# A change to a kernel

A Trainium2 kernel in Tile. Each change is traced through the code before it is run; then its result is given, and at the end why.

## The inputs

From the reference program:

~~~python
D_MODEL = 1024
BATCH = 1
SEQ = 1024
DEPTH = 2
DEC_BATCH = 8
DEC_SEQ = 8
PAST_LEN = 1024
PAGE_SIZE = 128
CONV_DIM = D_MODEL // 2
CONV_WIDTH = 31
SB_HEADS = 8
SB_HEAD_DIM = 64
SB_DIM = SB_HEADS * SB_HEAD_DIM
SB_BIAS_INIT = -6.0
Q_BLOCK = 128
SC_DIM = D_MODEL // 2
SC_WIDTH = 3
POOL_DIM = D_MODEL // 2
POOL_WINDOWS = (2, 4, 8, 16)
POOL_GROUP = POOL_DIM // len(POOL_WINDOWS)
POOL_MAX = max(POOL_WINDOWS)
FFN_DIM = ((-(-8 * D_MODEL // 3) + 255) // 256) * 256
N_EVEN = (DEPTH + 1) // 2
N_ODD = DEPTH // 2
EPS = 1e-6
kernel_name = "hybrid_conformer_stickbreak_shortconv_pool_decode_step"
~~~

The reference program's inputs, by name, type and shape:

~~~text
x_prompt: float32 [1, 1024, 1024]
x_sample: float32 [8, 8, 1024]
cache_k: float32 [1, 80, 128, 8, 64]
cache_v: float32 [1, 80, 128, 8, 64]
state_conformer: float32 [1, 8, 30, 512]
state_shortconv: float32 [1, 8, 2, 512]
state_pool: float32 [1, 8, 15, 512]
page_table: int32 [8, 8]
norm_mix_g: float32 [2, 1024]
norm_ffn_g: float32 [2, 1024]
norm_final_g: float32 [1024]
w_in_even: float32 [1, 1024, 2560]
conv_a_w: float32 [1, 31, 512]
conv_a_b: float32 [1, 512]
ln_a_g: float32 [1, 512]
ln_a_b: float32 [1, 512]
sb_bias: float32 [1, 8]
w_out_even: float32 [1, 1024, 1024]
w_in_odd: float32 [1, 1024, 2048]
conv_c_w: float32 [1, 3, 512]
pool_w: float32 [1, 4, 128, 128]
pool_scale: float32 [1, 512]
w_out_odd: float32 [1, 1024, 1024]
w_ffn_in: float32 [2, 1024, 5632]
w_ffn_out: float32 [2, 2816, 1024]
~~~

## The kernel

This version passes the check below. Parts that the changes do not touch are left out, as marked.

~~~python
from contextlib import ExitStack
import concourse.bass as bass
import concourse.tile as tile
from concourse import mybir
from concourse._compat import with_exitstack
from concourse.masks import make_identity
F = mybir.dt.float32
FR = mybir.dt.float32r
I32 = mybir.dt.int32
AF = mybir.ActivationFunctionType
OP = mybir.AluOpType
PSUM = bass.MemoryType.PSUM
DRAM = bass.MemoryType.DRAM
D = 1024
SEQ = 1024
NS = 64
T = SEQ + NS
KC = D // 128
FFN = 2816
NF = FFN // 128
CW = 31
EPS = 1e-6
EXT = CW - 1 + SEQ
SCW = 8 + CW - 1
def f32(ap):
    return ap.bitcast(F)
class Grp:
    def __init__(self, c0, c1, w):
        self.c0, self.c1, self.n, self.w = c0, c1, c1 - c0, w
        self.blocks = [(a, min(a + w, c1 - c0)) for a in range(0, c1 - c0, w)]
        self.t0, self.t1 = c0 // 128, -(-c1 // 128)
        self.cs = slice(c0, c1)
HALF = 512
GA = Grp(0, HALF, 512)
GB = Grp(HALF, T, 288)
GT = Grp(0, T, 364)
def parts(g, acc, *flat):
    k = sum(b - a == g.w for a, b in g.blocks)
    yield (acc[:, 0:k, :g.w],) + tuple(f[:, 0:k * g.w].rearrange("p (b n) -> p b n", b=k) for f in flat)
    if k < len(g.blocks):
        yield (acc[:, k, :g.n - k * g.w],) + tuple(f[:, k * g.w:g.n] for f in flat)
@with_exitstack
def trunk_kernel(ctx, tc, x_prompt, x_sample, cache_k, cache_v, state_conformer, state_shortconv, state_pool,
                 page_table, norm_mix_g, norm_ffn_g, norm_final_g, w_in_even, conv_a_w, conv_a_b, ln_a_g, ln_a_b,
                 sb_bias, w_out_even, w_in_odd, conv_c_w, pool_w, pool_scale, w_out_odd, w_ffn_in, w_ffn_out,
                 y_p, y_s, k_p, v_p, k_s, v_s, conv_p, conv_s, sc_p, sc_s, pool_p, pool_s):
    nc = tc.nc
    pe, act, dve, pool, sp = nc.tensor, nc.scalar, nc.vector, nc.gpsimd, nc.sync
    consts = ctx.enter_context(tc.tile_pool(name="consts", bufs=1))
    wpool = ctx.enter_context(tc.tile_pool(name="wpool", bufs=3))
    hpool = ctx.enter_context(tc.tile_pool(name="hpool", bufs=1))
    dram = ctx.enter_context(tc.tile_pool(name="dram", bufs=1, space=DRAM))
    ctx.enter_context(tc.manual_schedule())
    gstack = ExitStack()
    tmpbox = [gstack.enter_context(tc.tile_pool(name="tmpg", bufs=4, side="right")), 640]
    def tmp():
        return tmpbox[0].tile([128, tmpbox[1]], F, name="tmp")
    ident = consts.tile([128, 128], F, name="ident")
    make_identity(nc, ident)
    ones = consts.tile([128, 128], F, name="ones")
    dve.memset(ones, 1.0)
    eps = consts.tile([128, 1], F, name="eps")
    dve.memset(eps, EPS)
    par = consts.tile([128, 200], F, name="par")
    CONVW, MIXG, FFNG, FING, CONVB, LNG, LNB, SCWT, PSC = 0, 124, 140, 156, 164, 168, 172, 176, 188
    ss = consts.tile([128, 1152], F, name="ss")
    pool.memset(ss, 0.0)
    rr = consts.tile([128, T], F, name="rr")
    rstd = consts.tile([128, 9], F, name="rstd")
    nw = consts.tile([128, 2, 9], F, name="nw")
    hb = hpool.tile([128, KC, T], F, name="hb")
    park = dram.tile([128, KC, T], F, name="park")
    def pc(c):
        return par[:, c:c + 1]
    seq = []
    def add_in(w, c0):
        seq.append((w.rearrange("(k p) n -> p k n", p=128)[:, :, c0:c0 + 128], 8))
    def add_out(w, g, o):
        seq.append((w.rearrange("(k p) n -> p k n", p=128)[:, 2 * g:2 * g + 2, o * 512:o * 512 + 512], 2))
    def add_ffn(l):
        for g in range(NF // 2 + 1):
            if g < NF // 2:
                for f in (2 * g, 2 * g + 1):
                    add_in(w_ffn_in[l], f * 128)
                    add_in(w_ffn_in[l], FFN + f * 128)
            if g:
                for o in range(2):
                    add_out(w_ffn_out[l], g - 1, o)
    EVEN = [(j, c) for c in range(4) for j in (0, 1, 2, 3)] + [(4, c) for c in range(4)]
    for _ in range(2):
        for j, c in EVEN:
            add_in(w_in_even[0], 512 * j + c * 128)
    for _ in range(2):
        for n in range(8):
            add_in(w_out_even[0], n * 128)
        add_ffn(0)
    ODD = [(j, c) for c in range(4) for j in (3, 1, 2, 0)]
    for j, c in ODD:
        add_in(w_in_odd[0], j * 512 + c * 128)
    for n in range(8):
        add_in(w_out_odd[0], n * 128)
    add_ffn(1)
    stage, hls = {}, {}
    nxt = [0, 0]
    def w_load(upto):
        while nxt[0] < min(upto, len(seq)):
            i = nxt[0]
            src, kt = seq[i]
            stage[i] = wpool.tile([128, 1024], F, name="stage", bufs=3)
            sp.dma_start(stage[i].rearrange("p (k n) -> p k n", k=kt), src)
            nxt[0] += 1
    def w_split(upto):
        while nxt[1] < min(upto, len(seq)):
            i = nxt[1]
            w_load(i + 1)
            st = stage.pop(i)
            hl = wpool.tile([128, 2, 1024], FR, name="hl", bufs=3)
            act.activation(hl[:, 0], st, AF.Copy)
            for c in (slice(0, 512), slice(512, 1024)):
                pool.tensor_tensor(hl[:, 1, c], st[:, c], f32(hl[:, 0, c]), op=OP.subtract)
            hls[i] = hl.rearrange("p s (k n) -> p s k n", k=seq[i][1])
            nxt[1] += 1
    wj = [0]
    def w_next(live=0):
        j = wj[0]
        wj[0] += 1
        w_split(j + 3 - live)
        w_load(j + 6 - live)
        return hls.pop(j)
    def mm3(g, acc, wh, wl, x, first, last):
        for s, (w, xi) in enumerate(((wh, 0), (wh, 1), (wl, 0))):
            for b, (c0, c1) in enumerate(g.blocks):
                pe.matmul(acc[:, b, :c1 - c0], w, x[:, xi, c0:c1],
                          start=first and s == 0, stop=last and s == 2)
    def split(dst, src, g=None):
        if g is None:
            act.activation(dst[:, 0], src, AF.Copy)
            dve.tensor_tensor(dst[:, 1], src, f32(dst[:, 0]), op=OP.subtract)
        else:
            act.activation(dst[:, 0], src, AF.Copy, scale=g)
            dve.scalar_tensor_tensor(dst[:, 1], src, g, f32(dst[:, 0]), op0=OP.mult, op1=OP.subtract)
    def add_squares(g, src, first):
        if first:
            act.activation(ss[:, g.cs], src, AF.Square)
            return
        t = tmp()
        act.activation(t[:, :g.n], src, AF.Square)
        pool.tensor_tensor(ss[:, g.cs], ss[:, g.cs], t[:, :g.n], op=OP.add)
    def norm_cols(ps, count, t0, t1):
        m = ps()
        c = slice(t0, t1)
        for t in range(t0, t1):
            pe.matmul(m[:, t:t + 1], ss[:, t * 128:t * 128 + 128], ones[:, 0:1], start=True, stop=True)
        r = rstd[:, c]
        act.activation(r, m[:, c], AF.Sqrt, bias=eps, scale=1.0 / count)
        dve.tensor_scalar(nw[:, 0, c], m[:, c], 1.0 / count, EPS, op0=OP.mult, op1=OP.add)
        dve.reciprocal(r, r)
        dve.tensor_tensor(nw[:, 1, c], r, r, op=OP.mult)
        dve.tensor_tensor(nw[:, 1, c], nw[:, 1, c], nw[:, 0, c], op=OP.mult)
        dve.tensor_scalar(nw[:, 1, c], nw[:, 1, c], -0.5, 1.5, op0=OP.mult, op1=OP.add)
        dve.tensor_tensor(r, r, nw[:, 1, c], op=OP.mult)
    def norm_a(g, ps, count):
        norm_cols(ps, count, g.t0, g.t1)
        k = g.t1 - g.t0
        dg = tmp()
        dve.tensor_tensor(dg[:, :k * 128].rearrange("p (t n) -> p t n", t=k),
                          ident[:, None, :].to_broadcast([128, k, 128]),
                          rstd[:, g.t0:g.t1, None].to_broadcast([128, k, 128]), op=OP.mult)
        return dg
    def spread(g, ps, src, scale):
        for c0 in range(0, g.n, 512):
            c1 = min(c0 + 512, g.n)
            m = ps()
            pe.matmul(m[:, :c1 - c0], ones, src[:, c0:c1], start=True, stop=True)
            act.activation(rr[:, g.c0 + c0:g.c0 + c1], m[:, :c1 - c0], AF.Copy, scale=scale)
    def norm_b(g, ps, dg):
        spread(g, ps, dg, 1.0)
    def scaled(g, dst, acc):
        for a, d, r in parts(g, acc, dst, rr[:, g.cs]):
            dve.tensor_tensor(d, a, r, op=OP.mult)
    def added(g, dst, acc):
        for a, d in parts(g, acc, dst):
            dve.tensor_tensor(d, a, d, op=OP.add)
    post = []
    late = []
    def flush():
        todo, low_parts = post[:], late[:]
        post.clear()
        late.clear()
        for f in todo + low_parts:
            f()
    K0 = list(range(KC))
    def block(g, a, h, x, ks=K0, mid=None, slot=None):
        for i, k in enumerate(ks):
            if i == 4 and mid:
                mid()
            if slot and i in (2, 4, 6):
                slot()
            mm3(g, a, h[:, 0, k], h[:, 1, k], x[k], k == ks[0], k == ks[-1])
    def pair(g, accs, x, ks, hooks, slot=None):
        st = ((accs(), w_next()), (accs(), w_next(1)))
        for i, k in enumerate(ks):
            for a, h in st:
                mm3(g, a, h[:, 0, k], h[:, 1, k], x[k], k == ks[0], k == ks[-1])
            for f in hooks.get(k, []):
                f()
            if slot and i < KC - 1:
                slot()
        return st[0][0], st[1][0]
    flow = []
    def bg():
        while flow:
            try:
                next(flow[0])
                return
            except StopIteration:
                flow.pop(0)
    def drain():
        while flow:
            for piece in flow[0]:
                assert piece is not None
            flow.pop(0)
    def run_in(g, accs, x, evacs, hooks, ks=K0, tail=(lambda: None,) * 2):
        a0, a1 = pair(g, accs, x, K0, hooks)
        evacs[0](a0)
        evacs[1](a1)
        for i, e in enumerate(evacs[2:]):
            h = w_next()
            a = accs()
            end = i == len(evacs) - 3
            block(g, a, h, x, ks if end else K0, flush)
            if end:
                tail[0]()
            e(a)
            if end:
                tail[1]()
        flush()
    lowq = []
    def low(n=0):
        while len(lowq) > n:
            lowq.pop(0)()
    def prep(g, x, n, gain, squares=False):
        o, i = x[n][:, :, :g.n], hb[:, n, g.cs]
        act.activation(o[:, 0], i, AF.Copy, scale=gain)
        if squares:
            add_squares(g, i, n == 0)
        lowq.append(lambda: dve.scalar_tensor_tensor(o[:, 1], i, gain, f32(o[:, 0]), op0=OP.mult, op1=OP.subtract))
    def mix_operand(g, x, ks):
        for c in ks:
            split(x[c][:, :, :g.n], hb[:, c, g.cs])
            sp.dma_start(hb[:, c, g.cs], park[:, c, g.cs])
    def run_out(g, accs, x, gcol, ks=K0, slot=lambda: None):
        def fin(n, a):
            added(g, hb[:, n, g.cs], a)
            add_squares(g, hb[:, n, g.cs], n == 0)
        a0, a1 = pair(g, accs, x, ks, {}, slot)
        fin(0, a0)
        fin(1, a1)
        for n in range(2, 6):
            slot()
            h = w_next()
            a = accs()
            block(g, a, h, x, ks, slot=slot)
            fin(n, a)
        slot()
        a0, a1 = pair(g, accs, x, K0, {k: [lambda k=k: prep(g, x, k, pc(gcol + k)), lambda: low(0)]
                                       for k in range(6)}, slot)
        w_split(wj[0] + 3)
        for n, a in ((6, a0), (7, a1)):
            fin(n, a)
            prep(g, x, n, pc(gcol + n))
            low(1)
        low()
    def norm_hooks(g, ps, count=D, at=(4, 6)):
        box = {}
        def fa():
            box["d"] = norm_a(g, ps, count)
        return {at[0]: [fa], at[1]: [lambda: norm_b(g, ps, box["d"])]}
    def out_block(g, a, h, i, hh):
        for k in range(2):
            mm3(g, a, h[:, 0, k, i * 128:i * 128 + 128], h[:, 1, k, i * 128:i * 128 + 128], hh[:, k], k == 0, k == 1)
    def run_ffn(g, accs, ps, hidp, x, last, sig=False, slot=lambda: None):
        G = NF // 2
        n = g.n
        hid = {}
        gate = {}
        def ev_g(a):
            t = tmp()
            scaled(g, t[:, :n], a)
            if sig:
                s = tmp()
                act.activation(s[:, :n], t[:, :n], AF.Sigmoid)
                pool.tensor_tensor(t[:, :n], t[:, :n], s[:, :n], op=OP.mult)
            else:
                act.activation(t[:, :n], t[:, :n], AF.Silu)
            gate["t"] = t
        def ev_u(f, a):
            if f // 2 not in hid:
                hid[f // 2] = hidp.tile([128, 2, 2, n], FR, name="hid")
            dst = hid[f // 2][:, f % 2]
            t = tmp()
            scaled(g, t[:, :n], a)
            u = gate.pop("t")
            def fin():
                pool.tensor_tensor(t[:, :n], t[:, :n], u[:, :n], op=OP.mult)
                act.activation(dst[:, 0], t[:, :n], AF.Copy)
                late.append(lambda: dve.tensor_tensor(dst[:, 1], t[:, :n], f32(dst[:, 0]), op=OP.subtract))
            post.append(fin)
        def one(f, which):
            h = w_next()
            a = accs()
            block(g, a, h, x, slot=slot)
            flush()
            ev_g(a) if which == 0 else ev_u(f, a)
            slot()
        for q in range(G + 1):
            if q < G:
                for f in (2 * q, 2 * q + 1):
                    if f == 0:
                        run_in(g, accs, x, [ev_g, lambda a: ev_u(0, a)], norm_hooks(g, ps))
                        slot()
                        continue
                    one(f, 0)
                    one(f, 1)
            if q == G:
                flush()
                flush()
                last(hid.pop(q - 1))
            elif q:
                hh = hid.pop(q - 1)
                for o in range(2):
                    h = w_next()
                    for i in range(4):
                        a = accs()
                        out_block(g, a, h, i, hh)
                        added(g, hb[:, o * 4 + i, g.cs], a)
                        if o == 0 and i == 1:
                            flush()
                        slot()
    pt = consts.tile([1, 64], I32, name="pt")
    def page_to(t, src, j):
        r = sp.value_load(pt[0:1, j:j + 1], min_val=0, max_val=cache_k.shape[1] - 1)
        sp.dma_start(t, src[0, bass.ds(r, 1)].rearrange("o t h d -> (o t) (h d)"))
    brow = consts.tile([128, 2], F, name="brow")
    bh = consts.tile([128, 2, 8], F, name="bh")
    late8 = consts.tile([128, 8], F, name="late8")
    early = consts.tile([128, 8], F, name="early")
    sel = consts.tile([128, 64], F, name="sel")
    halo = consts.tile([128, 4, CW - 1], F, name="halo")
    ip = consts.tile([128, 8], I32, name="ip")
    ij = consts.tile([128, 8], I32, name="ij")
# ... lines 352 to 367 left out
    x1p = x1stack.enter_context(tc.tile_pool(name="x1b", bufs=1, side="right"))
    x1 = [x1p.tile([128, 2, GB.n], FR, name=f"x1_{c}") for c in range(KC)]
    astack = ExitStack()
    x1ap = astack.enter_context(tc.tile_pool(name="x1a", bufs=1, side="right"))
    x1a = [x1ap.tile([128, 2, GA.n], FR, name=f"x1a_{c}") for c in range(KC)]
    pstack = ExitStack()
    mp = pstack.enter_context(tc.tile_pool(name="mp", bufs=2, space=PSUM))
    accstack = ExitStack()
    accbox = {}
    def acc_pool(g, bufs):
        accstack.close()
        accbox["p"] = accstack.enter_context(tc.tile_pool(name=f"acc{g.c0}_{g.n}", bufs=bufs, space=PSUM))
        accbox["g"] = g
    def accs():
        return accbox["p"].tile([128, len(accbox["g"].blocks), 512], F, name="acc")
    def ms():
        return mp.tile([128, 512], F, name="m")
    acc_pool(GA, 3)
    kstack = ExitStack()
    kp_ = kstack.enter_context(tc.tile_pool(name="kpool", bufs=1))
    kall = kp_.tile([128, 4, T], F, name="kall")
# ... lines 389 to 391 left out
    st = ststack.enter_context(tc.tile_pool(name="start", bufs=1, side="right"))
    pr1 = st.tile([128, 128], F, name="pr1")
    pr2 = st.tile([128, 128], F, name="pr2")
# ... lines 395 to 397 left out
    def load_x(hf, t):
        c = slice(hf * 512, hf * 512 + 512)
        xt[hf, t] = st.tile([128, D // 2], F, name="xt", bufs=10)
        if t < 8:
            sp.dma_start(xt[hf, t], x_prompt[0, t * 128:t * 128 + 128, c])
        else:
            sp.dma_start(xt[hf, t][:64], x_sample.rearrange("b q c -> (b q) c")[:, c])
# ... lines 405 to 408 left out
    for src, c0, n in ((norm_ffn_g.rearrange("l (c p) -> (l c) p", p=128), FFNG, 16),
                       (norm_final_g.rearrange("(c p) -> c p", p=128), FING, 8),
                       (conv_a_b.rearrange("l (c p) -> (l c) p", p=128), CONVB, 4),
                       (ln_a_g.rearrange("l (c p) -> (l c) p", p=128), LNG, 4),
                       (ln_a_b.rearrange("l (c p) -> (l c) p", p=128), LNB, 4),
                       (conv_c_w[0].rearrange("j (c p) -> (j c) p", p=128), SCWT, 12),
# ... lines 415 to 420 left out
    def rest():
        m = ms()
        pe.transpose(m[:, 0:124], pr1[:124], ident[:124, :124])
        pe.transpose(m[:, 124:192], pr2[:68], ident[:68, :68])
        dve.tensor_copy(par[:, 0:MIXG], m[:, 0:MIXG])
        dve.tensor_copy(par[:, FFNG:192], m[:, FFNG:192])
# ... lines 427 to 458 left out
    def tok(ap):
        return ap.rearrange("p (b q) -> p b q", b=8)
    glu_done = set()
    held = {}
    rowp = {}
    def rescaled(g, t, a):
        if a is None:
            dve.tensor_tensor(t[:, :g.n], t[:, :g.n], rr[:, g.cs], op=OP.mult)
        else:
            scaled(g, t[:, :g.n], a)
    def ev_av(g, c):
        def f(a, t=None):
            held["v"] = tmp() if t is None else t
            rescaled(g, held["v"], a)
        return f
    def ev_ag(g, c):
        def f(a, s=None):
            t, s = held.pop("v"), tmp() if s is None else s
            rescaled(g, s, a)
# ... lines 478 to 495 left out
        return f
    def rows_out(g, src, dst_p, dst_s, hp):
        kt = tmp().rearrange("p (t c) -> p t c", t=5)
        m = ms()
# ... lines 500 to 510 left out
    def ev_q(g, hp):
        return lambda a: scaled(g, qall[:, hp, g.cs], a)
    def ev_k(g, hp):
        def f(a):
            scaled(g, kall[:, hp, g.cs], a)
            post.append(lambda: rows_out(g, kall[:, hp, g.cs], k_p, k_s, hp))
        return f
    def ev_v(g, hp):
        def f(a):
            t = tmp()
            scaled(g, t[:, :g.n], a)
            post.append(lambda: rows_out(g, t, v_p, v_s, hp))
        return f
    OFF = 5
    def conv_a(ep, cp):
        g, last = GA, []
        for c in range(4):
# ... lines 528 to 530 left out
            ext = ep.tile([128, CW - 1 + HALF], F, name="ext")
            a2 = ep.tile([128, HALF], F, name="a2", bufs=2)
            acc = cp.tile([128, 512], F, name="cacc", bufs=2)
            pool.memset(ext[:, 0:CW - 1], 0.0)
            act.activation(ext[:, CW - 1:], a, AF.Copy)
            def otap(j):
                t = a2 if j == 0 else ep.tile([128, HALF], F, name="tapb", bufs=2)
                act.activation(t, ext[:, j:j + HALF], AF.Copy, scale=pc(CONVW + j * 4 + c))
                if j:
                    pool.tensor_tensor(a2, a2, t, op=OP.add)
# ... lines 541 to 557 left out
    def conv_b(ep, cp):
        stc = {}
        def load_state(c):
            stc[c] = ep.tile([128, 2, 128], F, name="stc", bufs=2)
            for i in range(2):
                sp.dma_start(stc[c][:120, i], state_conformer[0, 4 * i:4 * i + 4, :, c * 128:c * 128 + 128]
                             .rearrange("b r c -> (b r) c"))
        load_state(0)
        for c in range(4):
            assert (GB.c0, c) in glu_done
            a, s = aall[:, c, HALF:SEQ], tok(aall[:, c, SEQ:T])
            ext = ep.tile([128, CW - 1 + HALF + 8 * SCW], F, name="ext")
            es = ext[:, CW - 1 + HALF:].rearrange("p (b r) -> p b r", b=8)
            acc = cp.tile([128, 512], F, name="cacc")
# ... lines 572 to 575 left out
            def tap(o, i, j):
                w = pc(CONVW + j * 4 + c)
                if j == 0:
                    dve.tensor_scalar(o, i, w, pc(CONVB + c), op0=OP.mult, op1=OP.add)
                else:
                    dve.scalar_tensor_tensor(o, i, w, o, op0=OP.mult, op1=OP.add)
            LATE = 6
# ... lines 583 to 604 left out
        n, cs = g.n, g.cs
        for i in range(3):
            pool.tensor_tensor(ss[:, cs], ss[:, cs] if i else aall[:, 0, cs], aall[:, i + 1, cs], op=OP.add)
        for _ in range(4):
# ... lines 609 to 619 left out
        for _ in range(3):
# ... lines 621 to 638 left out
    def attention(g):
        i0, i1 = g.t0, g.t0 + 4
        NKEY = 128 * i1
        units = [(h, i) for h in range(8) for i in range(i1 - 1, i0 - 1, -1)]
        with ExitStack() as es_:
            pa = es_.enter_context(tc.tile_pool(name=f"pa{g.c0}", bufs=1))
            zp = es_.enter_context(tc.tile_pool(name=f"zp{g.c0}", bufs=1, space=PSUM, side="right"))
            op_ = es_.enter_context(tc.tile_pool(name=f"op{g.c0}", bufs=1, space=PSUM, side="right"))
            qz = [pa.tile([128, HALF], FR, name=f"qz{i}") for i in range(2)]
# ... lines 648 to 650 left out
            def operands(h):
                hp, hh = divmod(h, 2)
                r, o = slice(hh * 64, hh * 64 + 64), slice(64 - hh * 64, 128 - hh * 64)
                k = kt_[h] = pa.tile([128, NKEY], FR, name="kt", bufs=2)
                q = qa[h] = pa.tile([128, HALF], FR, name="qa", bufs=2)
# ... lines 656 to 663 left out
            def load_v(h):
                vrow[h] = pa.tile([128, i1, 64], F, name="vrow", bufs=2)
                sp.dma_start(vrow[h], v_p[0, 0].rearrange("(t p) h d -> p t h d", p=128)[:, 0:i1, h])
            bt, qt, wt = {}, {}, {}
            def s1(u):
# ... lines 669 to 673 left out
                z = zp.tile([128, 1 if g is GA else 2, 512], F, name="z2")
# ... lines 675 to 678 left out
                q = qt[u] = pa.tile([128, NKEY], F, name="q2", bufs=2)
                be = bt[u] = pa.tile([128, NKEY], F, name="be", bufs=2)
# ... lines 681 to 684 left out
            def s2(u):
                n = 128 * (units[u][1] + 1)
                be, q = bt[u], qt.pop(u)
                e = q[:, n - 128:n][:, ::-1]
                dve.tensor_tensor_scan(e, e, ident[:, ::-1], 0.0, op0=OP.mult, op1=OP.max)
                if n > 128:
                    e = q[:, 0:n - 128][:, ::-1]
                    dve.tensor_tensor_scan(e, e, ones[:, 0:1].to_broadcast([128, n - 128]), q[:, n - 128:n - 127],
                                           op0=OP.mult, op1=OP.mult)
                dve.tensor_tensor(be[:, 0:n - 1], be[:, 0:n - 1], q[:, 1:n], op=OP.mult)
            def s3(u):
                i = units[u][1]
                be = bt.pop(u)
                w = wt[u] = pa.tile([128, i1, 128], F, name="wt")
                for j0 in range(0, i + 1, 4):
                    n = min(4, i + 1 - j0)
                    m = ms().rearrange("p (j n) -> p j n", j=4)
                    for j in range(n):
                        pe.transpose(m[:, j], be[:, (j0 + j) * 128:(j0 + j) * 128 + 128], ident)
                    act.activation(w[:, j0:j0 + n], m[:, :n], AF.Copy)
            def s4(u):
                h, i = units[u]
                hp, hh = divmod(h, 2)
                w = wt.pop(u)
                o = op_.tile([64, 128], F, name="o2")
                for j in range(i + 1):
                    pe.matmul(o, vrow[h][:, j], w[:, j], start=j == 0, stop=j == i)
                act.activation(qall[hh * 64:hh * 64 + 64, hp, i * 128:i * 128 + 128], o, AF.Copy)
# ... lines 713 to 738 left out
    def sample():
        units = [(bp, kb, b2) for bp in range(4) for kb in range(3) for b2 in range(2)]
        kpages = [(2 * bp + b2) * 8 + 3 * kb + i for bp, kb, b2 in units for i in range((3, 3, 2)[kb])]
        NK = 1032
        NB = (384, 384, 264)
        with ExitStack() as es_:
            sa = es_.enter_context(tc.tile_pool(name="sa", bufs=1))
            zp = es_.enter_context(tc.tile_pool(name="zps", bufs=1, space=PSUM, side="right"))
            op_ = es_.enter_context(tc.tile_pool(name="ops", bufs=1, space=PSUM, side="right"))
            kst = {}
            KP = 6
            def load_k(upto):
                while len(kst) < min(upto, 64):
                    j = kpages[len(kst)]
                    kst[j] = sa.tile([128, 512], F, name="kst", bufs=KP)
                    page_to(kst[j], cache_k, j)
            qb = sa.tile([128, 2, 576], FR, name="qb")
            pool.memset(f32(qb), 0.0)
            vnew = sa.tile([128, 512], F, name="vnew")
            pool.memset(vnew[64:128], 0.0)
            sp.dma_start(vnew[0:64], v_s.rearrange("a b q h d -> (a b q) (h d)"))
            def fill_q(bp):
                t = qb.rearrange("p b (h x) -> p b h x", h=4)
                for hh in range(2):
                    r = slice(hh * 64, hh * 64 + 64)
                    i = qall[r, :, SEQ + 16 * bp:SEQ + 16 * bp + 16].rearrange("p h (b q) -> p b h q", b=2)
                    o = [t[r, :, :, 64 * s + 8 * hh:64 * s + 8 * hh + 8] for s in range(2)]
                    act.activation(o[0], i, AF.Copy)
                    dve.tensor_tensor(o[1], i, f32(o[0]), op=OP.subtract)
            vst, nv = {}, [0]
            def load_v(upto):
                while nv[0] < min(upto, 32):
                    i = nv[0]
                    nv[0] += 1
                    vst[i] = sa.tile([128, 2, 512], F, name="vst", bufs=2)
                    for k in range(2):
                        page_to(vst[i][:, k], cache_v, 2 * i + k)
            z, zs, bet, qf, kth = {}, {}, {}, {}, {}
            def trans(u, pr, i):
# ... lines 778 to 780 left out
                if i == 0:
                    load_k(kpages.index(j) + n)
                    kth[u, pr] = sa.tile([128, 2, 2, 384], FR, name="kth", bufs=2)
# ... lines 784 to 799 left out
            def score(u, pr):
                bp, kb, b2 = units[u]
                if pr == 0:
                    z[u] = zp.tile([128, 512], F, name="z")
                t = kth.pop((u, pr))
                n = NB[kb]
                for i in range(2):
                    hp = 2 * pr + i
                    q = qb[:, b2, hp * 128:hp * 128 + 128]
                    for s in range(2):
                        pe.matmul(z[u][:, :n], q, t[:, s, i, :n], start=hp == 0 and s == 0, stop=hp == 3 and s == 1)
            def score_b(u):
# ... lines 812 to 814 left out
                if b2 == 0:
                    zs[bp] = sa.tile([128, 384], F, name="zs")
# ... lines 817 to 819 left out
                if b2 == 1:
                    if kb == 0:
                        bet[bp] = sa.tile([128, NK], F, name="bet")
                        qf[bp] = sa.tile([128, NK], F, name="qf")
# ... lines 824 to 827 left out
            def weights(bp):
                b, q = bet[bp], qf[bp]
                new = q[:, 1024:NK][:, ::-1]
                dve.tensor_tensor(b[:, 1024:], b[:, 1024:], early, op=OP.mult)
                dve.tensor_tensor_scan(new, new, late8[:, ::-1], 1.0, op0=OP.mult, op1=OP.max)
                for c, i in ((slice(512, 1024), q[:, 1024:1025]), (slice(0, 512), q[:, 512:513])):
                    past = q[:, c][:, ::-1]
                    dve.tensor_tensor_scan(past, past, ones[:, 0:1].to_broadcast([128, 512]), i, op0=OP.mult,
                                           op1=OP.mult)
                    yield
            def weights_b(bp):
                b, q = bet[bp], qf.pop(bp)
                dve.tensor_tensor(b[:, 0:NK - 1], b[:, 0:NK - 1], q[:, 1:NK], op=OP.mult)
                wx[bp] = sa.tile([128, 128], F, name="wx")
                dve.memset(wx[bp], 0.0)
                for b2 in range(2):
                    c = 8 * (2 * bp + b2)
                    act.activation(wx[bp][64 * b2:64 * b2 + 64, c:c + 8], b[64 * b2:64 * b2 + 64, 1024:], AF.Copy)
            def weights_t(bp):
                b = bet.pop(bp)
                t = wts[bp] = sa.tile([128, 9, 128], F, name="wts")
                for c0, n in ((0, 4), (4, 4), (8, 1)):
                    m = ms()
                    for c in range(n):
                        src = b[:, (c0 + c) * 128:(c0 + c) * 128 + 128] if c0 < 8 else wx.pop(bp)
                        pe.transpose(m[:, c * 128:c * 128 + 128], src, ident)
                    act.activation(t[:, c0:c0 + n], m[:, :n * 128].rearrange("p (c r) -> p c r", r=128), AF.Copy)
            fins = []
            vpages = [(bp, b2, k) for bp in range(4) for b2 in range(2) for k in range(8)]
            def pv(i):
                bp, b2, k = vpages[i]
                if k == 0:
                    osum[bp] = op_.tile([64, 512], F, name="o")
# ... lines 861 to 871 left out
                def fin():
                    m = ms()
                    b = 2 * bp + b2
                    for hp in range(4):
                        pe.matmul(m[:, hp * 16:hp * 16 + 16], ob[:, hp * 128:hp * 128 + 128],
                                  sel[:64, hp * 16:hp * 16 + 16], start=True, stop=True)
                    mv = m[:, 0:64].rearrange("p (h r) -> p h r", h=4)
                    for hh in range(2):
                        act.activation(qall[hh * 64:hh * 64 + 64, :, SEQ + 8 * b:SEQ + 8 * b + 8],
                                       mv[hh * 64:hh * 64 + 64, :, hh * 8:hh * 8 + 8], AF.Copy)
# ... lines 882 to 894 left out
            while s < len(steps) or chain or pvq or fins:
# ... lines 896 to 927 left out
                yield 2
    def in_proj(g, x, first, slot):
        evs = [(ev_av, ev_ag, ev_q, ev_k, ev_v)[j](g, c) for j, c in EVEN]
        for i in range(first, len(evs)):
# ... lines 932 to 952 left out
    def flow_ab():
        while "start" not in phase:
            yield None
        with tc.tile_pool(name="conv", bufs=1) as ep, \
                tc.tile_pool(name="cacc", bufs=1, space=PSUM, side="right") as cp:
            yield from conv_a(ep, cp)
        yield from conv_norm(GA)
        while "B" not in phase:
            yield None
        yield from attention(GA)
    flow.append(flow_ab())
    turn = [0]
    def slot_a():
        t, turn[0] = turn[0] - 6, turn[0] + 1
        if 0 <= t < 2 * KC and t % 2 == 0:
            feed(GB, x1, t // 2)
        if t == 2 * KC + 3:
            phase["d"] = norm_a(GB, ms, D)
        if t == 2 * KC + 6:
            norm_b(GB, ms, phase.pop("d"))
            ststack.close()
            phase["start"] = True
        bg()
# ... lines 976 to 981 left out
    rowp["crow"] = rstack.enter_context(tc.tile_pool(name="crowp", bufs=1, side="right")).tile(
# ... lines 983 to 988 left out
    hidp = hstack.enter_context(tc.tile_pool(name="hid0", bufs=2, side="right"))
    knew = consts.tile([128, 4, NS], F, name="knew")
    act.activation(knew, kall[:, :, SEQ:T], AF.Copy)
    def flow_c():
        yield from attention(GB)
        kstack.close()
        with tc.tile_pool(name="convb", bufs=1) as ep, \
                tc.tile_pool(name="caccb", bufs=1, space=PSUM, side="right") as cp:
            conv, attn = conv_b(ep, cp), sample()
            some, wait = True, False
            while some:
                some = False
                piece = next(attn, 0)
                if piece != 1:
                    wait = not wait
                    if wait or not piece:
                        some = next(conv, 0) != 0
                some = some or piece != 0
                yield 1
        yield from conv_norm(GB)
    flow.append(flow_c())
    mix_operand(GA, x1, K0)
    run_out(GA, accs, x1, FFNG, slot=bg)
    def last_a(hh):
        drain()
        for o in range(2):
            h = w_next()
            for i in range(4):
                n = o * 4 + i
                a = accs()
                out_block(GA, a, h, i, hh)
                mix_operand(GB, x1, [n])
                added(GA, hb[:, n, GA.cs], a)
                sp.dma_start(park[:, n, GA.cs], hb[:, n, GA.cs])
    run_ffn(GA, accs, ms, hidp, x1, last_a, sig=True, slot=bg)
    hstack.close()
    acc_pool(GB, 3)
    run_out(GB, accs, x1, FFNG)
    tstack, r1stack = ExitStack(), ExitStack()
    sq = list(range(KC))
    def slot_d():
        turn[0] += 1
        if sq and turn[0] % 4 == 0:
            n = sq.pop(0)
            add_squares(GA, hb[:, n, GA.cs], n == 0)
    def to_mixer(hh):
        nonlocal x1
        assert not sq
        x1stack.close()
        gstack.close()
        tmpbox[:] = [tstack.enter_context(tc.tile_pool(name="tmps", bufs=3, side="right")), 1152]
        r1p = r1stack.enter_context(tc.tile_pool(name="r1", bufs=1, side="right"))
        x1 = [r1p.tile([128, 2, T], FR, name=f"x1t_{c}") for c in range(KC)]
        for o in range(2):
            h = w_next()
            for i in range(4):
                n = o * 4 + i
                a = accs()
                out_block(GB, a, h, i, hh)
                added(GB, hb[:, n, GB.cs], a)
                sp.dma_start(park[:, n, GB.cs], hb[:, n, GB.cs])
                add_squares(GB, hb[:, n, GB.cs], n == 0)
                prep(GT, x1, n, pc(MIXG + 8 + n))
                low(1)
        low()
    with tc.tile_pool(name="hid0b", bufs=2) as hidp:
        run_ffn(GB, accs, ms, hidp, x1, to_mixer, slot=slot_d)
    acc_pool(GT, 2)
    UX = 15 + SEQ
    with tc.tile_pool(name="mx", bufs=1) as mx:
        st2 = mx.tile([128, 2, 512], F, name="st2")
# ... lines 1060 to 1062 left out
        pws = mx.tile([128, 4, 128], F, name="pws")
        sp.dma_start(pws, pool_w[0].rearrange("g c d -> c g d"))
        pwp = mx.tile([128, 2, 4, 128], FR, name="pwp")
        split(pwp, pws)
        rcnt = mx.tile([128, 16], F, name="rcnt")
        pool.iota(rcnt, pattern=[[1, 16]], base=1, channel_multiplier=0, allow_small_or_imprecise_dtypes=True)
        dve.reciprocal(rcnt, rcnt)
        rowc = mx.tile([128, 512], F, name="rowc")
        rowu = mx.tile([128, 512], F, name="rowu")
        cur = {}
        def ev_gb(c):
            def f(a):
                t = tmp()
                scaled(GT, t[:, :T], a)
                dve.tensor_tensor(hb[:, c], hb[:, c], t[:, :T], op=OP.mult)
            return f
        def ev_gc(c):
            def f(a):
                cur["gc"] = tmp()
                scaled(GT, cur["gc"][:, :T], a)
            return f
        def ev_xv(c):
            def f(a):
# ... lines 1086 to 1088 left out
                def f2():
                    pool.tensor_tensor(g[:, :T], g[:, :T], t[:, :T], op=OP.mult)
                    ext = mx.tile([128, 2 + SEQ + 80], F, name="ext1")
# ... lines 1092 to 1115 left out
        def ev_u(c):
            def f(a):
                t = tmp()
                scaled(GT, t[:, :T], a)
                def f2():
                    ux = mx.tile([128, UX + 8 * 23], F, name="ux")
                    us = ux[:, UX:].rearrange("p (b r) -> p b r", b=8)
                    pool.memset(ux[:, 0:15], 0.0)
                    act.activation(ux[:, 15:UX], t[:, 0:SEQ], AF.Copy)
                    act.activation(us[:, :, 15:], tok(t[:, SEQ:T]), AF.Copy)
                    m = ms()
                    pe.transpose(m[:, 0:120], st2[:120, 1, c * 128:c * 128 + 128], ident[:120, :120])
                    act.activation(us[:, :, 0:15], m[:, 0:120].rearrange("p (b r) -> p b r", b=8), AF.Copy)
                    m = ms()
                    pe.transpose(m[:79, 0:128], t[:, SEQ - 15:T], ident)
                    act.activation(rowu[:79, c * 128:c * 128 + 128], m[:79, 0:128], AF.Copy)
                    if c == 3:
                        sp.dma_start(pool_p[0, 0], rowu[0:15])
                        for b in range(8):
                            sp.dma_start(pool_s[0, b, 7:15], rowu[15 + 8 * b:15 + 8 * b + 8])
                    e = mx.tile([128, UX + 8 * 23], F, name="e")
                    n = UX + 8 * 23
                    dve.tensor_tensor(e[:, 1:n], ux[:, 1:n], ux[:, 0:n - 1], op=OP.add)
                    bufs = [e, ux]
                    lo = 1
                    for d in range(c):
                        s, o = bufs
                        sh = 2 << d
                        dve.tensor_tensor(o[:, lo + sh:n], s[:, lo + sh:n], s[:, lo:n - sh], op=OP.add)
                        lo += sh
                        bufs = [o, s]
                    s = bufs[0]
                    w = 2 << c
                    ssm = s[:, UX:].rearrange("p (b r) -> p b r", b=8)
                    pl = t
                    dve.scalar_tensor_tensor(pl[:, w:SEQ], s[:, 15 + w:UX], 1.0 / w, t[:, w:SEQ], op0=OP.mult,
                                             op1=OP.subtract)
                    dve.scalar_tensor_tensor(tok(pl[:, SEQ:T]), ssm[:, :, 15:], 1.0 / w, tok(t[:, SEQ:T]),
                                             op0=OP.mult, op1=OP.subtract)
                    dve.tensor_tensor(s[:, 15:15 + w], s[:, 15:15 + w], rcnt[:, 0:w], op=OP.mult)
                    dve.tensor_tensor(pl[:, 0:w], s[:, 15:15 + w], t[:, 0:w], op=OP.subtract)
                    pp = mx.tile([128, 2, T], FR, name="pp")
                    split(pp, pl[:, :T])
                    def f3():
                        for c0, c1 in GT.blocks:
                            m = ms()
                            for s_, (wi, xi) in enumerate(((0, 0), (0, 1), (1, 0))):
                                pe.matmul(m[:, :c1 - c0], pwp[:, wi, c], pp[:, xi, c0:c1], start=s_ == 0,
                                          stop=s_ == 2)
                            act.activation(hb[:, 4 + c, c0:c1], m[:, :c1 - c0], AF.Copy, scale=pc(PSC + c))
                    post.append(f3)
                post.append(f2)
            return f
        evs = [(ev_gb, ev_gc, ev_xv, ev_u)[j](c) for j, c in ODD]
        KS = [4, 5, 6, 7, 0, 1, 2, 3]
        run_in(GT, accs, x1, evs, norm_hooks(GT, ms), ks=KS,
               tail=(lambda: mix_operand(GT, x1, KS[:1]), lambda: mix_operand(GT, x1, KS[1:7])))
# ... lines 1173 to 1175 left out
    def to_y(hh):
        r1stack.close()
        accstack.close()
        yp = ystack.enter_context(tc.tile_pool(name="yp", bufs=1, side="right"))
        blkp = ystack.enter_context(tc.tile_pool(name="blkp", bufs=6, space=PSUM))
        y = yp.tile([128, 9, D], F, name="y")
        gall = yp.tile([128, D], F, name="gall")
        sp.dma_start(gall, bass.AP(tensor=norm_final_g.tensor, offset=norm_final_g.offset, ap=[[0, 128], [1, D]]))
        h0, h1 = w_next(), w_next(1)
        def item(q):
# ... lines 1186 to 1188 left out
            a = blkp.tile([128, 512], F, name="blk")[:, :c1 - c0]
# ... lines 1190 to 1230 left out
        LAG = 2
# ... lines 1232 to 1239 left out
    with tc.tile_pool(name="hid1", bufs=2) as hidp:
# ... lines 1241 to 1245 left out
_INS = ['x_prompt', 'x_sample', 'cache_k', 'cache_v', 'state_conformer', 'state_shortconv', 'state_pool', 'page_table',
        'norm_mix_g', 'norm_ffn_g', 'norm_final_g', 'w_in_even', 'conv_a_w', 'conv_a_b', 'ln_a_g', 'ln_a_b', 'sb_bias',
        'w_out_even', 'w_in_odd', 'conv_c_w', 'pool_w', 'pool_scale', 'w_out_odd', 'w_ffn_in', 'w_ffn_out']
_OUTS = [((1, 1024, 1024), 'float32'), ((8, 8, 1024), 'float32'),
# ... lines 1250 to 1254 left out
def kernel(**inputs):
# ... lines 1256 to 1262 left out
    for name in _INS:
        a = _np.ascontiguousarray(inputs[name])
        arrays[f"in_{name}_dram"] = a
        args.append(nc.dram_tensor(f"in_{name}_dram", a.shape, _mybir.dt.from_np(a.dtype), kind="ExternalInput").ap())
    for i, (shape, dtype) in enumerate(_OUTS):
        dt = _mybir.dt.from_np(_np.dtype(dtype))
        args.append(nc.dram_tensor(f"out_{i}_dram", shape, dt, kind="ExternalOutput").ap())
# ... lines 1270 to 1274 left out
~~~

## The check

Each version is built for the chip and then run in the instruction-level simulator with its race detector on. The run must end, and the outputs must be finite and agree with the reference within bounds. A version can fail by a data race, a semaphore race, a deadlock, NaN or inf, wrong values, a read of memory that it has not written, or a refusal by the build. The simulator fills memory that was never written with NaN and refuses most reads of bytes that still belong to an earlier tile. Tile gives a tile its slot at its first write; tiles of one tag take their slots in the order in which the code first writes them, while other ready work may be reordered; a deadlock over slots is found when the kernel is built.

## Change 1, to the kernel above

~~~diff
--- before.py
+++ after.py
@@ -72,20 +72,31 @@
     park = dram.tile([128, KC, T], F, name="park")
     def pc(c):
         return par[:, c:c + 1]
-    seq = []
+    loads, seq = [], []
+    def add_load(src, kt):
+        loads.append((src, kt))
+        return len(loads) - 1
+    def in_load(w, c0):
+        return add_load(w.rearrange("(k p) n -> p k n", p=128)[:, :, c0:c0 + 128], 8)
     def add_in(w, c0):
-        seq.append((w.rearrange("(k p) n -> p k n", p=128)[:, :, c0:c0 + 128], 8))
+        seq.append((in_load(w, c0), None, 0))
     def add_out(w, g, o):
-        seq.append((w.rearrange("(k p) n -> p k n", p=128)[:, 2 * g:2 * g + 2, o * 512:o * 512 + 512], 2))
-    def add_ffn(l):
+        seq.append((add_load(w.rearrange("(k p) n -> p k n", p=128)[:, 2 * g:2 * g + 2, o * 512:o * 512 + 512], 2),
+                    None, 0))
+    def add_ffn(l, plain=NF):
         for g in range(NF // 2 + 1):
             if g < NF // 2:
                 for f in (2 * g, 2 * g + 1):
-                    add_in(w_ffn_in[l], f * 128)
-                    add_in(w_ffn_in[l], FFN + f * 128)
+                    if f < plain:
+                        add_in(w_ffn_in[l], f * 128)
+                        add_in(w_ffn_in[l], FFN + f * 128)
+                    else:
+                        a = in_load(w_ffn_in[l], f * 128), in_load(w_ffn_in[l], FFN + f * 128)
+                        seq.extend(a + (r,) for r in range(4))
             if g:
                 for o in range(2):
                     add_out(w_ffn_out[l], g - 1, o)
+    PLAIN = 3
     EVEN = [(j, c) for c in range(4) for j in (0, 1, 2, 3)] + [(4, c) for c in range(4)]
     for _ in range(2):
         for j, c in EVEN:
@@ -93,7 +104,7 @@
     for _ in range(2):
         for n in range(8):
             add_in(w_out_even[0], n * 128)
-        add_ffn(0)
+        add_ffn(0, (NF, PLAIN)[_])
     ODD = [(j, c) for c in range(4) for j in (3, 1, 2, 0)]
     for j, c in ODD:
         add_in(w_in_odd[0], j * 512 + c * 128)
@@ -103,29 +114,54 @@
     stage, hls = {}, {}
     nxt = [0, 0]
     def w_load(upto):
-        while nxt[0] < min(upto, len(seq)):
+        while nxt[0] < min(upto, len(loads)) and nxt[0] - 4 not in stage:
             i = nxt[0]
-            src, kt = seq[i]
-            stage[i] = wpool.tile([128, 1024], F, name="stage", bufs=3)
+            src, kt = loads[i]
+            stage[i] = wpool.tile([128, 1024], F, name="stage", bufs=4)
             sp.dma_start(stage[i].rearrange("p (k n) -> p k n", k=kt), src)
             nxt[0] += 1
+    def need(upto):
+        a, b, _ = seq[min(upto, len(seq)) - 1]
+        return max(a, b or 0) + 1
+    sums = {}
     def w_split(upto):
         while nxt[1] < min(upto, len(seq)):
             i = nxt[1]
-            w_load(i + 1)
-            st = stage.pop(i)
+            w_load(need(i + 1))
+            a, b, r = seq[i]
             hl = wpool.tile([128, 2, 1024], FR, name="hl", bufs=3)
-            act.activation(hl[:, 0], st, AF.Copy)
-            for c in (slice(0, 512), slice(512, 1024)):
-                pool.tensor_tensor(hl[:, 1, c], st[:, c], f32(hl[:, 0, c]), op=OP.subtract)
-            hls[i] = hl.rearrange("p s (k n) -> p s k n", k=seq[i][1])
+            lo, hi = slice(0, 512), slice(512, 1024)
+            if b is None:
+                st = stage.pop(a)
+                act.activation(hl[:, 0], st, AF.Copy)
+                for c in (lo, hi):
+                    pool.tensor_tensor(hl[:, 1, c], st[:, c], f32(hl[:, 0, c]), op=OP.subtract)
+                hls[i] = hl.rearrange("p s (k n) -> p s k n", k=loads[a][1])
+            else:
+                sg, su = stage[a], stage[b]
+                if r == 0:
+                    sums["a"], sums["b"] = (sums["p"].tile([128, n], F, name=f"sum{n}") for n in (1024, 512))
+                    sa, sb = sums["a"], sums["b"]
+                    dve.tensor_tensor(sb[:, lo], su[:, lo], su[:, hi], op=OP.add)
+                    dve.tensor_tensor(sa[:, hi], sg[:, lo], su[:, lo], op=OP.subtract)
+                    dve.tensor_tensor(sa[:, lo], sb[:, lo], sg[:, lo], op=OP.subtract)
+                sa, sb = sums["a"], sums["b"]
+                if r == 2:
+                    dve.tensor_tensor(sa[:, hi], sg[:, hi], sa[:, lo], op=OP.subtract)
+                src = ((sa[:, lo], sa[:, hi]), (sb[:, lo], sg[:, lo]), (su[:, hi], sg[:, hi]), (sa[:, hi],))[r]
+                for c, x in zip((lo, hi), src):
+                    act.activation(hl[:, 0, c], x, AF.Copy)
+                    pool.tensor_tensor(hl[:, 1, c], x, f32(hl[:, 0, c]), op=OP.subtract)
+                if r == 3:
+                    stage.pop(a), stage.pop(b)
+                hls[i] = hl.rearrange("p s (f k n) -> p s f k n", f=2, k=4)
             nxt[1] += 1
     wj = [0]
     def w_next(live=0):
         j = wj[0]
         wj[0] += 1
         w_split(j + 3 - live)
-        w_load(j + 6 - live)
+        w_load(need(j + 6 - live))
         return hls.pop(j)
     def mm3(g, acc, wh, wl, x, first, last):
         for s, (w, xi) in enumerate(((wh, 0), (wh, 1), (wl, 0))):
@@ -279,7 +315,7 @@
     def out_block(g, a, h, i, hh):
         for k in range(2):
             mm3(g, a, h[:, 0, k, i * 128:i * 128 + 128], h[:, 1, k, i * 128:i * 128 + 128], hh[:, k], k == 0, k == 1)
-    def run_ffn(g, accs, ps, hidp, x, last, sig=False, slot=lambda: None):
+    def run_ffn(g, accs, ps, hidp, x, last, sig=False, slot=lambda: None, forms=None):
         G = NF // 2
         n = g.n
         hid = {}
@@ -295,12 +331,13 @@
                 act.activation(t[:, :n], t[:, :n], AF.Silu)
             gate["t"] = t
         def ev_u(f, a):
+            t = tmp()
+            scaled(g, t[:, :n], a)
+            gated(f, t, gate.pop("t"))
+        def gated(f, t, u):
             if f // 2 not in hid:
                 hid[f // 2] = hidp.tile([128, 2, 2, n], FR, name="hid")
             dst = hid[f // 2][:, f % 2]
-            t = tmp()
-            scaled(g, t[:, :n], a)
-            u = gate.pop("t")
             def fin():
                 pool.tensor_tensor(t[:, :n], t[:, :n], u[:, :n], op=OP.mult)
                 act.activation(dst[:, 0], t[:, :n], AF.Copy)
@@ -313,9 +350,50 @@
             flush()
             ev_g(a) if which == 0 else ev_u(f, a)
             slot()
+        def strassen(f):
+            w2 = n // 2
+            def prod(acc, h, i, b):
+                for k in range(4):
+                    xk = forms[b](k)
+                    for s, (wi, xi) in enumerate(((0, 0), (0, 1), (1, 0))):
+                        pe.matmul(acc[:, :w2], h[:, wi, i, k], xk[:, xi], start=k == 0 and s == 0,
+                                  stop=k == 3 and s == 2)
+            def add(out, acc, x):
+                dve.tensor_tensor(out, acc[:, :w2], x, op=OP.add)
+            a, b = slice(0, w2), slice(w2, n)
+            X, h = accs(), w_next()
+            prod(X[:, 0], h, 0, "t2")
+            prod(X[:, 1], h, 1, "t3")
+            flush()
+            slot()
+            Y, h = accs(), w_next()
+            prod(Y[:, 0], h, 0, "t1")
+            prod(Y[:, 1], h, 1, "b11")
+            G_, U, P = tmp(), tmp(), tmp()
+            act.activation(G_[:, a], Y[:, 1, :w2], AF.Copy)
+            Z, h = accs(), w_next()
+            prod(Z[:, 0], h, 0, "t4")
+            add(U[:, a], X[:, 0], G_[:, a])
+            add(U[:, b], X[:, 1], U[:, a])
+            add(P[:, b], Y[:, 0], U[:, b])
+            add(G_[:, b], Y[:, 0], U[:, a])
+            prod(Z[:, 1], h, 1, "b21")
+            W, h = accs(), w_next()
+            prod(W[:, 0], h, 0, "b22")
+            add(P[:, a], Z[:, 0], U[:, b])
+            add(G_[:, a], Z[:, 1], G_[:, a])
+            add(G_[:, b], W[:, 0], G_[:, b])
+            act.activation(G_[:, :n], G_[:, :n], AF.Silu)
+            gated(f, P, G_)
+            slot()
         for q in range(G + 1):
             if q < G:
                 for f in (2 * q, 2 * q + 1):
+                    if forms and f >= PLAIN:
+                        if f == PLAIN:
+                            forms["switch"]()
+                        strassen(f)
+                        continue
                     if f == 0:
                         run_in(g, accs, x, [ev_g, lambda a: ev_u(0, a)], norm_hooks(g, ps))
                         slot()
@@ -1033,7 +1111,8 @@
             add_squares(GA, hb[:, n, GA.cs], n == 0)
     def to_mixer(hh):
         nonlocal x1
-        assert not sq
+        assert not sq and not jobs
+        fstack.close()
         x1stack.close()
         gstack.close()
         tmpbox[:] = [tstack.enter_context(tc.tile_pool(name="tmps", bufs=3, side="right")), 1152]
@@ -1051,8 +1130,57 @@
                 prep(GT, x1, n, pc(MIXG + 8 + n))
                 low(1)
         low()
+    def make_forms(g, fp, gcol):
+        w2 = g.n // 2
+        n1, n2 = slice(g.c0, g.c0 + w2), slice(g.c0 + w2, g.c1)
+        l, r = slice(0, w2), slice(w2, g.n)
+        xs = [fp.tile([128, 3 * w2], F, name=f"xs{k}") for k in range(4)]
+        tt = [[fp.tile([128, 2, g.n], FR, name=f"tt{k}_{i}") for i in range(2)] for k in range(4)]
+        jobs = []
+        def normed(out, c, cs):
+            dve.scalar_tensor_tensor(out, hb[:, c, cs], pc(gcol + c), rr[:, cs], op0=OP.mult, op1=OP.mult)
+        def job(k):
+            b21, b22, b11 = xs[k][:, l], xs[k][:, r], xs[k][:, g.n:]
+            def j1():
+                normed(xs[k][:, 0:g.n], k + 4, g.cs)
+                normed(b11, k, n1)
+            def j2():
+                t, u = tmp(), tmp()
+                b12 = t[:, r]
+                normed(b12, k, n2)
+                dve.tensor_tensor(t[:, l], b12, b11, op=OP.subtract)
+                dve.tensor_tensor(u[:, l], b22, b12, op=OP.subtract)
+                dve.tensor_tensor(t[:, r], b22, t[:, l], op=OP.subtract)
+                dve.tensor_tensor(u[:, r], b21, t[:, r], op=OP.subtract)
+                for o, x in zip(tt[k], (t, u)):
+                    act.activation(o[:, 0], x[:, :g.n], AF.Copy)
+                    pool.tensor_tensor(o[:, 1], x[:, :g.n], f32(o[:, 0]), op=OP.subtract)
+            return [j1, j2]
+        for k in range(4):
+            jobs += job(k)
+        def switch():
+            while jobs:
+                jobs.pop(0)()
+            for k in range(4):
+                split(x1[4 + k][:, :, l], xs[k][:, g.n:])
+            for k in range(4):
+                split(x1[k][:, :, :g.n], xs[k][:, 0:g.n])
+        forms = {"b21": lambda k: x1[k][:, :, l], "b22": lambda k: x1[k][:, :, r], "b11": lambda k: x1[4 + k][:, :, l],
+                 "switch": switch}
+        for i, (a, b) in enumerate((("t1", "t2"), ("t3", "t4"))):
+            forms[a] = lambda k, i=i: tt[k][i][:, :, l]
+            forms[b] = lambda k, i=i: tt[k][i][:, :, r]
+        return forms, jobs
     with tc.tile_pool(name="hid0b", bufs=2) as hidp:
-        run_ffn(GB, accs, ms, hidp, x1, to_mixer, slot=slot_d)
+        fstack = ExitStack()
+        fp = sums["p"] = fstack.enter_context(tc.tile_pool(name="forms", bufs=1))
+        forms, jobs = make_forms(GB, fp, FFNG)
+        def slot_f():
+            if not jobs or wj[0] < jstart:
+                return slot_d()
+            jobs.pop(0)()
+        jstart = wj[0] + 3
+        run_ffn(GB, accs, ms, hidp, x1, to_mixer, slot=slot_f, forms=forms)
     acc_pool(GT, 2)
     UX = 15 + SEQ
     with tc.tile_pool(name="mx", bufs=1) as mx:
~~~

### Trace

1. Hunks in diff order.
 - `seq` becomes entries `(a, b, r)` over a new list `loads`. `add_ffn(l, plain)` emits two loads and four entries for `f >= plain`; `PLAIN = 3`, used by the second layer-0 pass only.
 - `w_load`, `need`, `w_split`, `w_next`: tag `stage` goes from 3 to 4 slots, a guard on `stage` is added, and tiles `sum1024`/`sum512` appear.
 - `run_ffn`: `ev_u` is cut into `ev_u` and `gated`; `strassen` uses tags `acc`, `tmp`, `hid`.
 - `to_mixer` asserts `jobs` is empty and closes `fstack`.
 - `make_forms`: pool `forms`, tiles `xs*` and `tt*`, overwrite of `x1`; `slot_f` and `jstart`.

2. Entry order. For l=0, second pass, `seq` holds f0 (2), f1 (2), f2 (2), f3 (4), out g0 (2), then f4 (4), f5 (4), out g1 (2), and so on. `run_ffn` consumes two in `run_in`, two per `one` pair, four `w_next` per `strassen`, two per out round, and `last` takes the final two. The order is the same. Layer 1 and the GA pass keep `plain=NF`.

3. Can `w_load` be blocked from a load that a split needs? Loads are split and popped in order. At entry r=0 all loads below `a` are popped, so `a-4` and `b-4`, both below `a`, are not in `stage`. The loop runs, and `sg, su = stage[a], stage[b]` finds both. The pair stays until `stage.pop(a), stage.pop(b)` at r=3. Prefetch can then take two more slots, and the third stops because `nxt[0] - 4` equals `a`. No load waits for a slot whose release comes later in the code.

4. `hl`, 3 slots. `w_split(j + 3)` writes entry j+2 into the slot of j-1. In `strassen` both `prod` calls of one `h` precede the next `w_next`, so the readers of j-1 are already issued. Entry r=3 writes only the low half because `src` has one element. The only read is `prod(W[:, 0], h, 0, "b22")`, index f=0, the low half, so the unwritten half is never read.

5. Weight sums. With A11=sg lo, A12=sg hi, A21=su lo, A22=su hi: sb=A21+A22=S1, sa hi=A11-A21=S3, sa lo=S1-A11=S2. At r=2, sa hi becomes A12-S2=S4, after r=0 has read S3. `stage` is laid out (k n), so lo is k 0-3 and hi is k 4-7, as `f=2, k=4` expects. `sums` has one slot per name; the next f's first write follows the previous r=3 in code, so the readers are issued first. `sums["p"]` is set before `run_ffn`; the first form entry is base+6 and `run_out` splits only to base+2. The name exists in time.

6. Activation forms. `t[:, l]`=B12-B11=T1, `u[:, l]`=B22-B12=T3. Then `t[:, r]`=B22-T1=T2 overwrites B12 after both of its uses. `u[:, r]`=B21-T2, the negative of T4. The names t1,t2 map to tile 0 and t3,t4 to tile 1. Widths: w2=288, n1=512..800, n2=800..1088, `xs` 864 columns with b11 in 576..864. All in bounds.

7. Is the sign of T4 mishandled? P1=Y1, P6=X0, P7=X1, P5=Y0, -P4=Z0, P2=Z1, P3=W0. U[a]=P6+P1, U[b]=+P7, P[b]=P5+U3, which is the up-right block. P[a]=Z0+U3=U3-P4, up-left. G[a]=P2+P1, gate-left. G[b]=P5+U2+P3, gate-right. The added sign matches the negated form. `Silu` goes on the gate, and `gated(f, P, G_)` multiplies. `normed` already contains `rr` and the gain, so dropping `scaled` is correct.

8. When are the forms taken? `jstart` is base+3, first met at `one(1, 0)`, after `norm_b` wrote `rr`. The eight jobs fill that call's four slots and the four of `one(1, 1)`. `added` first changes `hb` in the out blocks of q=1, after f=3, where `switch` also empties the list. `switch` overwrites `x1` after f=2's last matmul; `b11` comes from `xs`, so nothing is taken from an overwritten part. `sq` gets eighty slots in the out rounds alone, against 32 needed, so the assert holds.

9. Tag `tmp`, four slots. In `strassen(2q+1)` the pending `late` of f=2q still reads P(2q). The new G_, U, P make four. After `gated`, U is dead, so `add_squares` may take the fourth beside G_, P, P(2q). The out round's `flush` at i=1 then runs `fin` and the old low part. For jobs, the worst is the last j2 after `ev_u(1)`: g1, u1, t, u, again four. Since a slot is given at the first write and freed after the last access, four suffice at every point counted.

10. PSUM. `acc_pool(GB, 3)` is 3×2 banks plus `mp` 2: eight. X, Y, Z take three slots; W takes X's slot after `add(U[:, a]...)` and `add(U[:, b]...)`, already issued. The two products of a tile lie in separate banks, so one `start` does not clear the other's bits (the Trainium skill on PSUM: the cleared zero region is one 2 KiB bank over the quadrants written). Each added vector instruction has at most one PSUM input. The W bank left unwritten is not read.

11. SBUF in the GB FFN, bytes per partition. Printed consts about 12992, wpool 16384+24576, hb 34816, x1 36864, tmpg 10240, hid0b 18432: 154304. Forms: 13824+36864+6144=56832. Total 211136 against about 208 KiB (224 KiB less 16 KiB scratch, as the Trainium skill's SBUF page counts it). It fits by about 1,700 on the printed tiles.

12. The fourth `stage` slot costs 4096 everywhere. During the sample flow: 152256 (consts, wpool, hb, x1, tmpg, hid0) + 54336 (printed `sa`) + 5440 (printed `convb`) = 212032, about 800 below. The pool of `ob` is in a left-out line; if it has its own 2048 there, the sum passes the limit. GB attention printed is 210624, and `mx` about 209500 with `ev_xv` partly left out. These totals cannot be completed, so they stay as a risk rather than a finding.

13. `hid`, two slots: hid(q) is first written by `fin` of f=2q inside `strassen(2q+1)`, while hid(q-1) awaits its out round; hid(q-2) is finished. Low parts of f=2q-1 run in `strassen(2q)`'s flush, before the out blocks that read them. `fstack.close()` comes after the last form has been used, above `hid0b` on the left stack.

14. Weighing. Algebra, order of loads, slots and banks all close. The riskiest new access is `switch` writing over `x1`, closed by `f == PLAIN` coming after the last plain block and before any `added`. The remaining doubt is a refusal for space, from 4 KiB more of `stage` in phases with small printed margins. Forecast: the version should pass, with space as the main alternative.

Verdict before the run: it passes the check (chance of passing: 68 in 100).

### Result

The version passed the check. It also gave the right result on a Trainium2 chip.

## Why change 1 passed

A near version deadlocked:

~~~text
DeadlockException: Deadlock detected!
Tile stage_11389 (needed by I-11390, InstDMACopy from kernel.py::121) is waiting for a slot of tag 'stage' (without tag= or offset=, a tile's tag is its name) of pool 'wpool' (bufs=4); all of that tag's slots are held by stage_11040, stage_11042, stage_11277, stage_11356.
Tile tmp_11185 (needed by I-11187, InstTensorTensor from kernel.py::1151) is waiting for a slot of tag 'tmp' (without tag= or offset=, a tile's tag is its name) of pool 'tmpg' (bufs=4); all of that tag's slots are held by tmp_11108, tmp_11166, tmp_11182, tmp_11184.
If the tiles on a line above must be live at the same time, raise bufs= for their tag or give some of them another tag.
[cut]
~~~

From that version to this one (the hunks that bear on the fault; 2 others are left out):

~~~diff
--- before.py
+++ after.py
@@ -1138,23 +1141,20 @@
             dve.scalar_tensor_tensor(out, hb[:, c, cs], pc(gcol + c), rr[:, cs], op0=OP.mult, op1=OP.mult)
         def job(k):
-            box = {}
+            b21, b22, b11 = xs[k][:, l], xs[k][:, r], xs[k][:, g.n:]
             def j1():
-                box["b12"] = tmp()
                 normed(xs[k][:, 0:g.n], k + 4, g.cs)
-                normed(xs[k][:, g.n:], k, n1)
-                normed(box["b12"][:, :w2], k, n2)
+                normed(b11, k, n1)
             def j2():
-                b12 = box["b12"][:, :w2]
-                b21, b22, b11 = xs[k][:, l], xs[k][:, r], xs[k][:, g.n:]
-                t = box["t"] = tmp(), tmp()
-                dve.tensor_tensor(t[0][:, l], b12, b11, op=OP.subtract)
-                dve.tensor_tensor(t[1][:, l], b22, b12, op=OP.subtract)
-                dve.tensor_tensor(t[0][:, r], b22, t[0][:, l], op=OP.subtract)
-                dve.tensor_tensor(t[1][:, r], b21, t[0][:, r], op=OP.subtract)
-            def j3():
-                for i, t in enumerate(box["t"]):
-                    act.activation(tt[k][i][:, 0], t[:, :g.n], AF.Copy)
-                    pool.tensor_tensor(tt[k][i][:, 1], t[:, :g.n], f32(tt[k][i][:, 0]), op=OP.subtract)
-            return [j1, j2, j3]
+                t, u = tmp(), tmp()
+                b12 = t[:, r]
+                normed(b12, k, n2)
+                dve.tensor_tensor(t[:, l], b12, b11, op=OP.subtract)
+                dve.tensor_tensor(u[:, l], b22, b12, op=OP.subtract)
+                dve.tensor_tensor(t[:, r], b22, t[:, l], op=OP.subtract)
+                dve.tensor_tensor(u[:, r], b21, t[:, r], op=OP.subtract)
+                for o, x in zip(tt[k], (t, u)):
+                    act.activation(o[:, 0], x[:, :g.n], AF.Copy)
+                    pool.tensor_tensor(o[:, 1], x[:, :g.n], f32(o[:, 0]), op=OP.subtract)
+            return [j1, j2]
         for k in range(4):
             jobs += job(k)
~~~

The `tmp` tag is the tightest place: `tmpg` has four slots. `j2` allocates `t, u = tmp(), tmp()`, writes B12 into `b12 = t[:, r]`, and issues the splits in the same call, so no job's tile crosses an evacuation. At the last `j2`, after `ev_u` of f=1, the live tiles are the gate, the evacuated up tile, `t` and `u`: four.

The near version had three jobs per k, with `box["b12"] = tmp()` in `j1`, a pair in `j2` and the readers in `j3`. Counting slots, `one(1, 1)` runs j2 and j3 of k=1, then j1 of k=2, then `flush()` and `ev_u`, then j2 of k=2. Gate, b12, up tile and two `t` tiles make five. The message shows this: `tmp_11185`, needed by I-11187, a TensorTensor, waits while `tmp_11108`, `tmp_11166`, `tmp_11182` and `tmp_11184` hold the tag. Likely these are gate, b12, up tile and `t[0]`.

The gate and up tile are freed only by `fin` and its late part. These are issued in a later `flush()`, after `j3`, whose Pool subtraction needs `t[1]`. The wait on `stage_11389` is likely a consequence. The deciding rule, from the message and the slot rule stated with the check, is that all tiles live at once need a slot each.

The trace in hindsight. No step's conclusion is false here, but one figure is: step 11 puts the printed consts at about 12992 bytes, while those tiles come to 13216 with each padded to 32 bytes (`pt` alone takes 256). Step 9 decided it: it named the last `j2` after `ev_u(1)` as the worst point and counted "again four", which recounts as gate, up tile, `t`, `u`, and this is the point that made five in the near version.

With the 224 bytes missing from consts added, step 11's total is 211360 and leaves about 1,470, and step 12's sample total is 212256 and leaves about 580; both still fit on the printed tiles. Step 12's open doubt, the pool of `ob` and the left-out part of `ev_xv`, rested on unprinted lines; the build settles that these phases fit. Step 7's signs are borne out by the right values in the simulator and on the chip.

To carry over. When helper jobs are interleaved with evacuations that share a tile tag, list every tile live at the worst slot, including those held by deferred closures, and compare the count with `bufs`. A tile carried from one job to the next counts at each evacuation between them.
